# A change to a kernel

A Trainium2 kernel in raw Bass. Each change is traced through the code before it is run; then its result is given, and at the end why.

## The inputs

From the reference program:

~~~python
D_MODEL = 2048
BATCH = 1
SEQ = 256
DEPTH = 1
DEC_BATCH = 8
DEC_SEQ = 16
PAST_LEN = 512
CHUNK = 64
CONV_WIDTH = 4
RMS_EPS = 1e-6
SSM_INNER = D_MODEL
SSM_HEAD_DIM = 64
SSM_HEADS = SSM_INNER // SSM_HEAD_DIM
SSM_GROUPS = 4
SSM_HEADS_PER_GROUP = SSM_HEADS // SSM_GROUPS
SSM_STATE = 128
SSM_CONV_DIM = SSM_INNER + 2 * SSM_GROUPS * SSM_STATE
LRU_WIDTH = D_MODEL
LRU_BLOCKS = 16
LRU_BLOCK_WIDTH = LRU_WIDTH // LRU_BLOCKS
LRU_C = 8.0
N_EXPERT_GROUPS = 4
EXPERTS_PER_GROUP = 8
N_EXPERTS = N_EXPERT_GROUPS * EXPERTS_PER_GROUP
TOP_K = 2
EXPERT_FF = D_MODEL // 4
MOE_BLOCK = 256
PLE_DIM = 256
OFF_Z = SSM_INNER
OFF_XBC = OFF_Z + SSM_CONV_DIM
OFF_DT = OFF_XBC + SSM_HEADS
OFF_GY = OFF_DT + LRU_WIDTH
OFF_XL = OFF_GY + LRU_WIDTH
OFF_GM = OFF_XL + D_MODEL
IN_DIM = OFF_GM + D_MODEL
kernel_name = 'hybrid_ssd_rglru_hiermoe_stream_step'
~~~

The reference program's inputs, by name, type and shape:

~~~text
x_prompt: float32 [1, 256, 2048]
x_sample: float32 [8, 16, 2048]
state_ssm: float32 [1, 8, 32, 64, 128]
state_ssm_conv: float32 [1, 8, 3, 3072]
state_lru: float32 [1, 8, 2048]
state_lru_conv: float32 [1, 8, 3, 2048]
p_prompt: float32 [1, 1, 256, 256]
p_sample: float32 [1, 8, 16, 256]
g_mix: float32 [1, 2048]
w_in: float32 [1, 2048, 13344]
conv_m_w: float32 [1, 4, 3072]
conv_m_b: float32 [1, 3072]
dt_bias: float32 [1, 32]
a_log: float32 [1, 32]
d_skip: float32 [1, 32]
g_ssm: float32 [1, 2048]
w_out_m: float32 [1, 2048, 2048]
conv_r_w: float32 [1, 4, 2048]
conv_r_b: float32 [1, 2048]
w_lru_a: float32 [1, 16, 128, 128]
b_lru_a: float32 [1, 2048]
w_lru_x: float32 [1, 16, 128, 128]
b_lru_x: float32 [1, 2048]
lru_lambda: float32 [1, 2048]
w_out_r: float32 [1, 2048, 2048]
w_o: float32 [1, 2048, 2048]
g_ffn: float32 [1, 2048]
w_router_group: float32 [1, 2048, 4]
b_router_group: float32 [1, 4]
w_router_expert: float32 [1, 2048, 32]
b_router_expert: float32 [1, 32]
w_exp_gate: float32 [1, 32, 2048, 512]
w_exp_up: float32 [1, 32, 2048, 512]
w_exp_down: float32 [1, 32, 512, 2048]
g_ple: float32 [1, 2048]
w_ple_gate: float32 [1, 2048, 2048]
w_ple: float32 [1, 256, 2048]
g_final: float32 [2048]
~~~

## The kernel

This version passes the check below. Parts that the changes do not touch are left out, as marked.

~~~python
import concourse.bass as bass
from concourse import mybir
from contextlib import ExitStack
PARAM_DMAS, CONSTS = 12, 14
SSD_LINKS, LRU_LINKS = 50, 23
D = 2048
KC = D // 128
SEQ, NSEQ, SLEN = 256, 8, 16
T = SEQ + NSEQ * SLEN
NT = T // 128
HEADS, HP, NST, GROUPS = 32, 64, 128, 4
HPG = HEADS // GROUPS
XBC = D + 2 * GROUPS * NST
TAPS = 4
HIST = TAPS - 1
PADDED = HIST + SEQ + NSEQ * (HIST + SLEN)
CONV = PADDED - HIST
S0 = SEQ + HIST
SPAD = SLEN + HIST
OFF_Z, OFF_X = 0, D
OFF_B, OFF_C = OFF_X + D, OFF_X + D + GROUPS * NST
OFF_DT = OFF_X + XBC
OFF_GY = OFF_DT + HEADS
OFF_XL = OFF_GY + D
OFF_GM = OFF_XL + D
OFF_GR = OFF_GM + D
EG, EPG = 4, 8
NE = EG * EPG
FF = D // 4
FC = FF // 128
SLOTS = 64
PASSES = T // SLOTS
PAIRS = NE // 2
COMB = 3 * NT
PLE = 256
EPS = 1e-6
SLAB = 256
SLABF = KC * SLAB
BIG = 1.0e30
P_GMIX, P_GFFN, P_GPLE, P_GSSM = 0, 16, 32, 48
P_BA, P_BX, P_LAM, P_CB = 64, 80, 96, 112
P_CW = 152
P_CR = P_CW + TAPS * 24
P_ROWS = P_CR + TAPS * 16
NCONV = 40
C_DT, C_CUM, C_DD, C_DDF = 0, 3, 6, 9
def hybrid_stream_step(nc, a, outs, scr):
    fp32, i32, bf16 = mybir.dt.float32, mybir.dt.int32, mybir.dt.bfloat16
    ALU, ACT, AX = mybir.AluOpType, mybir.ActivationFunctionType, mybir.AxisListType
# ... lines 50 to 53 left out
    with ctx:
        arena = ctx.enter_context(nc.sbuf_tensor("arena", [128, 53200], fp32))
        banks = [ctx.enter_context(nc.psum_tensor(f"bank{i}", [128, 512], fp32)) for i in range(8)]
        def sem(name):
            return ctx.enter_context(nc.semaphore(name))
        class Region:
            def __init__(self, start, size):
                self.at, self.end = start, start + size
            def take(self, n, parts=128):
                self.at += n
                assert self.at <= self.end, (self.at, self.end)
                return arena[0:parts, self.at - n:self.at]
        def v3(ap, x):
            return ap.rearrange("p (x y) -> p x y", x=x)
        RING, RA, RY, RH, RT = 0, 6 * SLABF, 6 * SLABF + 6144, 6 * SLABF + 2 * 6144, 6 * SLABF + 3 * 6144
        slot = [arena[:, s * SLABF:(s + 1) * SLABF] for s in range(6)]
        slab = [v3(s, KC) for s in slot]
        xnT = v3(arena[:, RA:RA + 6144], KC)
        x_res = v3(arena[:, RA:RA + 6144], NT)
        Y = v3(arena[:, RY:RY + 6144], KC)
        H = v3(arena[:, RH:RH + 6144], KC)
        x_in = v3(arena[:, RH:RH + 6144], NT)
        hist_rows = arena[0:NSEQ * HIST, RY:RY + XBC + D]
        keep = Region(RT, 4040)
        ident = keep.take(128)
        ones = keep.take(128)
        before = keep.take(128)
        causal = v3(keep.take(256), 2)
        stream_of = keep.take(NSEQ)
        pcol = keep.take(384)
        convmem = v3(keep.take(NCONV * 27), NCONV)
        tokcol = v3(keep.take(10 * HEADS), 10)
        lru_h0 = v3(keep.take(128), NSEQ)
        lru_end = v3(keep.take(16 * 9), 9)
        ss_acc = keep.take(T)
        rstdB = keep.take(T)
        dskip = keep.take(KC)
        lam_c = keep.take(KC)
        sm = keep.take(256)
        iota64 = keep.take(64)
        rtail = Region(keep.at, RT + 10192 - keep.at)
        mixed = v3(rtail.take(6144), KC)
# ... lines 96 to 110 left out
        BT, CT = rh.take(T), rh.take(T)
# ... lines 112 to 114 left out
        ytmp = [rh.take(T) for _ in range(2)]
        ysq = [rh.take(T) for _ in range(2)]
        dec = rh.take(NSEQ)
        rl = Region(3 * SLABF, 3 * SLABF)
        xl, gy, lr, li, la_, lt = (v3(rl.take(4 * T), 4) for _ in range(6))
        lw = v3(slot[2][:, 0:1024], 8)
        rm = Region(3 * SLABF, SLABF)
        sg_m, sg_r, t_m, t_r = ([rm.take(T) for _ in range(2)] for _ in range(4))
        rd = Region(3 * SLABF, SLABF)
        dt4, sel = slot[5][:, 1024:1024 + T], slot[5][:, 1024 + T:1024 + T + HEADS]
        dtT, dA, cumT, ddT, dtmp, dtmp2, rmask = (rd.take(T, 32) for _ in range(7))
        ddfT = rd.take(128, 32)
        dcol = rd.take(8, 32)
        w_dt = v3(slot[5][:, 512:512 + KC * HEADS], KC)
# ... lines 129 to 144 left out
        slab_loaded = [sem("slab_loaded0"), sem("slab_loaded1")]
        side_loaded = sem("side_loaded")
        proj_done, proj_free = sem("proj_done"), sem("proj_free")
# ... lines 148 to 153 left out
        y_mm, y_free, y_done, y_act = sem("y_mm"), sem("y_free"), sem("y_done"), sem("y_act")
        st_mm, hn_done, hn_stored = sem("st_mm"), sem("hn_done"), sem("hn_stored")
        dch = sem("dch")
        l_ex = sem("l_ex")
        l_mm, l_sig, l_la, l_at, l_w, l_s, l_done = (sem("l_mm"), sem("l_sig"), sem("l_la"), sem("l_at"),
                                                     sem("l_w"), sem("l_s"), sem("l_done"))
        rs_mm, rs_ms, rs_rt = sem("rs_mm"), sem("rs_ms"), sem("rs_rt")
        mix_mm, mix_sig, mix_done = sem("mix_mm"), sem("mix_sig"), sem("mix_done")
        x_again, wo_mm, wo_done = sem("x_again"), sem("wo_mm"), sem("wo_done")
        tails_T, tails_evac, tails_stored = sem("tails_T"), sem("tails_evac"), sem("tails_stored")
        xn2T = Y
        GATE_AT, UP_AT, DOWN_AT = 2 * SLABF, 4 * SLABF, 0
        ssq = v3(sm[:, 176:176 + 8 * NT], NT)
        rr = Region(RH + 2816, 2560)
        w_r = v3(rr.take(KC * 36), KC)
        rbias = rr.take(36)
        L = v3(rr.take(NT * 36), NT)
# ... lines 171 to 204 left out
        YCUT = 1280
# ... lines 206 to 231 left out
        w_in = a["w_in"]
        def staging(n):
            return nrm[n % 3]
        def cols(w, at):
            return w[0, :, ds(at, SLAB)].rearrange("(k p) c -> p k c", p=128)
        class Chain:
            def __init__(self, eng, s):
                self.eng, self.s, self.base, self.k = eng, s, 0, 0
            def __call__(self, ins):
                self.k += 1
                ins.then_inc(self.s, 1)
                self.eng.wait_ge(self.s, self.base + self.k)
            def loop(self, i, per):
                self.start = self.base + self.k
                self.base, self.k = self.start + i * per, 0
            def end(self, trips, per):
                assert self.k == per, self.k
                self.base, self.k = self.start + trips * per, 0
        def ridx_col(k, t):
            return ridx[:, k * NT + t:k * NT + t + 1]
        def spread(ap, n):
            return ap.unsqueeze(len(ap.shape)).broadcast_to(list(ap.shape) + [n])
        def spread_mid(ap, n):
            return ap.unsqueeze(1).broadcast_to([ap.shape[0], n] + list(ap.shape[1:]))
        def streams(ap):
            return ap[:, SEQ:T].rearrange("p (b t) -> p b t", t=SLEN)
        def pstreams(ap):
            return ap[:, S0:PADDED].rearrange("p (b t) -> p b t", t=SPAD)
        lru_rows = slot[5][:, 1536:1664]
        tail_rows = arena[0:27, 4 * SLABF:4 * SLABF + NCONV * 128]
# ... lines 262 to 266 left out
        def _(sp):
# ... lines 268 to 272 left out
            def load_slab(parity, w, at, used, count):
                sp.wait_ge(used, count)
                sp.sem_inc(wait_stop, 1)
                sp.dma_start(slab[parity], cols(w, at)).then_inc(slab_loaded[parity], 16)
            def ssd_loads(g):
# ... lines 278 to 283 left out
                if isinstance(g, int):
                    sp.dma_start(w_dt, w_in[0, :, OFF_DT:OFF_DT + HEADS].rearrange("(k p) c -> p k c", p=128)).then_inc(dt_loaded, 16)
                sp.wait_ge(cum_stored, 16)
                sp.wait_ge(dt_tr, 1)
# ... lines 288 to 299 left out
            with sp.Fori(0, GROUPS) as g:
                load_slab(0, w_in, g * 512 + OFF_XL, proj_done, 8 * g + 40)
                load_slab(1, w_in, g * 512 + OFF_XL + SLAB, proj_done, 8 * g + 42)
                sp.wait_ge(proj_done, 34)
                sp.wait_ge(l_mm, 4 * g + 1)
                for n, name in enumerate(("w_lru_a", "w_lru_x")):
                    sp.dma_start(lw[:, 4 * n:4 * n + 4, :], a[name][0, ds(g * 4, 4), :, :].rearrange("n k j -> k n j")).then_inc(side_loaded, 16)
                load_slab(0, w_in, g * 512 + OFF_GY, proj_done, 8 * g + 44)
                load_slab(1, w_in, g * 512 + OFF_GY + SLAB, proj_done, 8 * g + 46)
            with sp.Fori(0, 8) as i:
                sp.wait_ge(proj_done, 72)
                load_slab(0, w_in, i * SLAB + OFF_GM, mix_mm, 8 * i + 1)
                sp.wait_ge(proj_done, 74)
                load_slab(1, a["w_out_m"], i * SLAB, mix_mm, 8 * i + 2)
                load_slab(0, w_in, i * SLAB + OFF_GR, mix_mm, 8 * i + 4)
                load_slab(1, a["w_out_r"], i * SLAB, mix_mm, 8 * i + 6)
            sp.wait_ge(mix_mm, 66)
            w_gate, w_up, w_down = (v3(arena[:, at:at + 2 * SLABF], n) for at, n in ((GATE_AT, KC), (UP_AT, KC), (DOWN_AT, FC)))
            experts = ((w_gate, "w_exp_gate"), (w_up, "w_exp_up"), (w_down, "w_exp_down"))
            def load_part(e, i):
                dst, name = experts[i]
                w = a[name][0, ds(e, 1), :, :]
                if i < 2:
                    w = w.rearrange("o (p k) c -> p (o k) c", p=128)
                else:
                    w = w.rearrange("o (h p c) d -> p (o h) c d", h=2, p=128)
                    dst = dst.rearrange("p (h c) d -> p h c d", h=2)
                sp.dma_start(dst, w).then_inc(ew_loaded[i], 16)
            def load_expert(e, n):
                for i in range(3):
                    sp.wait_ge(e_step, n * 4 + (1, 2, 4)[i])
                    load_part(e, i)
            for b in range(8):
                load_slab(b % 2, a["w_o"], b * SLAB, wo_mm, max(3 * b, 1))
                if b == 2:
                    sp.wait_ge(mix_done, KC + 2)
                    load_part(0, 0)
                if b == 3:
                    sp.wait_ge(tails_stored, 96)
                    load_part(0, 1)
# ... lines 340 to 343 left out
            with sp.Fori(1, n_pass * NE) as n:
                sp.wait_ge(comb_done, (n // NE) * COMB + COMB + 1)
                sp.sem_inc(wait_stop, 1)
                load_expert(n % NE, n)
            sp.wait_ge(e_step, n_pass * (4 * NE) + 2)
            sp.sem_inc(wait_stop, 1)
            def load_ple(i, h):
                sp.dma_start(ple_slab[i % 2][h], cols(a["w_ple_gate"], i * 512 + h * SLAB)).then_inc(pslab[2 * (i % 2) + h], 16)
            load_ple(0, 0)
            sp.dma_start(w_ple_sb, a["w_ple"][0].rearrange("(k p) c -> p k c", p=128)).then_inc(ple_in, 16)
            load_ple(0, 1)
            for h in range(2):
                sp.wait_ge(comb_done, n_pass * COMB + 1 + 3 * (h + 1))
                sp.sem_inc(wait_stop, 1)
                load_ple(1, h)
            sp.wait_ge(comb_done, n_pass * COMB + 1 + COMB)
# ... lines 360 to 370 left out
        def _(pool):
# ... lines 372 to 403 left out
            def load_h0(jj, parity):
                pool.dma_start(h0[parity], a["state_ssm"][0].rearrange("b (c h) p n -> (h p) c b n", h=2)[:, ds(jj, 1)].rearrange("q o b n -> q (o b) n")
                               ).then_inc(h0_loaded[parity], 16)
# ... lines 407 to 409 left out
            def store_h(jj, parity):
                pool.wait_ge(hn_done, jj + 2)
                pool.dma_start(ssm_s[0].rearrange("b (c h) p n -> (h p) c b n", h=2)[:, ds(jj, 1)].rearrange("q o b n -> q (o b) n"),
                               h0[parity]).then_inc(hn_stored, 16)
                pool.wait_ge(hn_stored, jj * 16 + 16)
            with pool.Fori(0, KC // 2 - 1) as i:
                for j in range(2):
                    store_h(2 * i + j, j)
                    load_h0(2 * i + j + 2, j)
            for jj in (KC - 2, KC - 1):
                store_h(jj, jj % 2)
            pool.wait_ge(mix_mm, 4 * KC + 2)
            pool.wait_ge(tails_T, 11)
            for t in range(NT):
                src = a["x_prompt"][0, t * 128:(t + 1) * 128, :] if t < 2 else a["x_sample"].rearrange("b s d -> (b s) d")
                pool.dma_start(x_res[:, t, :], src).then_inc(x_again, 16)
            for t in range(NT):
                src = a["p_prompt"][0, 0, t * 128:(t + 1) * 128, :] if t < 2 else a["p_sample"][0].rearrange("b s d -> (b s) d")
                pool.dma_start(p_in[:, t, :], src).then_inc(p_loaded, 16)
            pool.dma_start(w_r[:, :, 0:EG], a["w_router_group"][0].rearrange("(k p) c -> p k c", p=128)).then_inc(router_in, 16)
            pool.dma_start(w_r[:, :, EG:36], a["w_router_expert"][0].rearrange("(k p) c -> p k c", p=128)).then_inc(router_in, 16)
# ... lines 431 to 439 left out
            with pool.Fori(0, n_pass) as p:
# ... lines 441 to 443 left out
                for n in range(2 * NT):
                    if n == 0:
                        pool.wait_ge(comb_done, p * COMB + COMB + 1)
                        pool.sem_inc(wait_stop, 1)
                    pool.indirect_dma_start(out=cg[n], out_offset=None, in_=y_d[:, :],
                                            in_offset=bass.IndirectOffsetOnAxis(ap=ridx_col(n % 2, n // 2), axis=0)).then_inc(comb_in[n], 16)
        @block.scalar
        def _(act):
            A = nc.scalar.activation
# ... lines 453 to 459 left out
            def rows(src, at, count):
                done = 0
                while done < count:
                    r = at + done
                    m = min(count - done, 128 - r % 128)
                    act.dma_start(prow[r % 128:r % 128 + m, r // 128, :], src[done:done + m, :]).then_inc(params_in, 16)
                    done += m
                    nonlocal n
                    n += 1
# ... lines 469 to 471 left out
            def square_tile(n, src, to):
                A(to, src, ACT.Square, accum_out=sm[:, ss_c + n:ss_c + n + 1]).then_inc(n_sq, 1)
                act.wait_ge(n_ms, n + 1)
                A(sm[:, rt_c + n:rt_c + n + 1], sm[:, ms_c + n:ms_c + n + 1], ACT.Sqrt).then_inc(n_rt, 1)
# ... lines 476 to 491 left out
            def to_padded(n, nconv, m):
                act.wait_ge(proj_done, n + 3)
                act.wait_ge(conv_done, nconv + 1)
                bank, r = banks[m % 2], raw[m % 2]
                A(r[:, HIST:S0], bank[:, 0:SEQ], ACT.Copy)
                A(pstreams(r)[:, :, HIST:SPAD], streams(bank[:, 0:T]), ACT.Copy).then_inc(proj_free, 1)
            def history():
                for b in range(2):
                    act.wait_ge(hist_T, b + 1)
                    A(convmem[:, 20 * b:20 * b + 20, HIST:27], v3(banks[6 + b][:, 0:480], 20), ACT.Copy).then_inc(hist_evac, 1)
                act.wait_ge(hist_T, 3)
                A(lru_h0, v3(banks[3][:, 0:128], NSEQ), ACT.Copy).then_inc(hist_evac, 1)
# ... lines 504 to 517 left out
            def ssd_group(g):
                first = isinstance(g, int)
                conv_out = [BT, CT] + [xsT[:, j, :] for j in range(4)]
                def silu(m):
                    act.wait_ge(conv_done, 6 * g + m + 3)
                    c = acc[m % 2]
                    A(conv_out[m][:, 0:SEQ], c[:, 0:SEQ], ACT.Silu)
                    A(streams(conv_out[m]), pstreams(c)[:, :, 0:SLEN], ACT.Silu).then_inc(silu_done, 1)
# ... lines 526 to 549 left out
                for j in range(4):
# ... lines 551 to 555 left out
                    A(ysq[j % 2], ytmp[j % 2], ACT.Square)
                    A(Y[:, 4 * g + j, :], ytmp[j % 2], ACT.Identity, scale=pcol[:, ds(4 * g + j + P_GSSM, 1)]).then_inc(y_act, 1)
            ssd_group(0)
            with act.Fori(1, GROUPS) as g:
                ssd_group(g)
            with act.Fori(0, GROUPS) as g:
                for m in range(4):
                    to_padded(8 * g + m + 40, 4 * g + m + 24, m)
                act.wait_ge(l_done, g + 1)
                for m in range(4, 8):
                    act.wait_ge(proj_done, 8 * g + m + 43)
                    A(gy[:, m - 4, :], banks[m % 2][:, 0:T], ACT.Gelu_apprx_tanh).then_inc(proj_free, 1)
                for m in range(4):
                    act.wait_ge(l_mm, 4 * g + m + 2)
                    b = 2 + 2 * (m % 2)
                    A(lr[:, m, :], banks[b][:, 0:T], ACT.Sigmoid, bias=pcol[:, ds(4 * g + m + P_BA, 1)])
                    A(li[:, m, :], banks[b + 1][:, 0:T], ACT.Sigmoid, bias=pcol[:, ds(4 * g + m + P_BX, 1)]).then_inc(l_sig, 1)
                act.wait_ge(l_la, g + 1)
                A(lr, la_, ACT.Exp).then_inc(l_ex, 1)
                A(lt, la_, ACT.Tanh).then_inc(l_at, 1)
                act.wait_ge(l_w, g + 1)
                A(la_, lt, ACT.Sqrt, scale=-1.0).then_inc(l_s, 1)
            act.wait_ge(rs_ms, 1)
            A(rstdB, rstdB, ACT.Sqrt).then_inc(rs_rt, 1)
            act.wait_ge(l_done, GROUPS + 1)
            with act.Fori(0, 8) as i:
                for src, dst in ((0, sg_m), (2, sg_r)):
                    for cc in range(2):
                        act.wait_ge(mix_mm, 8 * i + 2 * src + cc + 3)
                        act.wait_ge(mix_done, 2 * i + cc + 1)
                        A(dst[cc], banks[2 * src + cc][:, 0:T], ACT.Sigmoid).then_inc(mix_sig, 1)
            for q in range(10):
                act.wait_ge(tails_T, q + 1)
                A(tail_rows[:, 512 * q:512 * q + 512], banks[4 + q % 2][0:27, :], ACT.Copy).then_inc(tails_evac, 1)
            act.wait_ge(tails_T, 11)
            A(sm[0:16, 0:128], banks[4][0:16, 0:128], ACT.Copy).then_inc(tails_evac, 1)
            A(lru_rows, banks[4][:, 128:256], ACT.Copy).then_inc(tails_evac, 1)
            act.wait_ge(tails_evac, 12)
            act.dma_start(sconv_p[0, 0], tail_rows[0:3, 0:XBC]).then_inc(tails_stored, 16)
            act.dma_start(lconv_p[0, 0], tail_rows[0:3, XBC:XBC + D]).then_inc(tails_stored, 16)
            act.dma_start(sconv_s[0].rearrange("b k c -> (b k) c"), tail_rows[3:27, 0:XBC]).then_inc(tails_stored, 16)
            act.dma_start(lconv_s[0].rearrange("b k c -> (b k) c"), tail_rows[3:27, XBC:XBC + D]).then_inc(tails_stored, 16)
            act.dma_start(lru_p[0, 0].rearrange("(c p) -> c p", p=128), sm[0:16, 0:128]).then_inc(tails_stored, 16)
            act.dma_start(lru_s[0].rearrange("b (c p) -> (b c) p", p=128), lru_rows).then_inc(tails_stored, 16)
            def x_columns(b):
                act.wait_ge(wo_done, 3 * b + 3)
                for t in range(NT):
                    if b:
                        act.wait_ge(x_sq, 3 * (b - 1) + t + 1)
                    A(xtok[2][:, t * SLAB:(t + 1) * SLAB], x_res[:, t, b * SLAB:(b + 1) * SLAB], ACT.Square,
                      accum_out=ssq[:, t, b:b + 1]).then_inc(x_sq, 1)
                for c in range(2):
                    k = 2 * b + c
                    act.wait_ge(xT_tr, k + 1)
                    A(xn2T[:, k, :], banks[4 + c][:, 0:T], ACT.Identity, scale=pcol[:, P_GFFN + k:P_GFFN + k + 1]).then_inc(xT_evac, 1)
            act.wait_ge(p_T, 1)
            A(pT[:, 0, :], banks[6][:, 0:T], ACT.Copy).then_inc(p_evac, 1)
            A(pT[:, 1, :], banks[3][:, 0:T], ACT.Copy).then_inc(p_evac, 1)
            for b in range(8):
                x_columns(b)
# ... lines 616 to 630 left out
            with act.Fori(0, n_pass) as p:
                act.wait_ge(comb_done, p * COMB + COMB + 1)
                with act.Fori(0, PAIRS) as q:
                    for x in range(2):
                        E = p * NE + 2 * q + x
# ... lines 636 to 686 left out
        def _(dve):
            V = nc.vector
            link = Chain(dve, dch)
            TT, TS, STT = V.tensor_tensor, V.tensor_scalar, V.scalar_tensor_tensor
# ... lines 691 to 698 left out
            def norm_stats(n):
                dve.wait_ge(n_sq, n + 1)
                TS(sm[:, ms_c + n:ms_c + n + 1], sm[:, ss_c + n:ss_c + n + 1], 1.0 / D, EPS, ALU.mult, ALU.add).then_inc(n_ms, 1)
                dve.wait_ge(n_rt, n + 1)
                V.reciprocal(sm[:, rstd_c + n:rstd_c + n + 1], sm[:, rt_c + n:rt_c + n + 1]).then_inc(n_rc, 1)
            def norm_scale(n, src, to):
                dve.wait_ge(n_rc, n + 1)
                TS(to, src, sm[:, rstd_c + n:rstd_c + n + 1], None, ALU.mult).then_inc(n_scaled, 1)
            def norm_evict(n, gain, dst, t):
                for b in range(4):
                    dve.wait_ge(n_tr, 4 * n + b + 1)
                    TT(dst[:, 4 * b:4 * b + 4, t * 128:(t + 1) * 128], v3(banks[b][:, :], 4),
                       spread(pcol[:, gain + 4 * b:gain + 4 * b + 4], 128), ALU.mult).then_inc(n_evac, 1)
# ... lines 712 to 849 left out
            with dve.Fori(0, GROUPS) as g:
# ... lines 851 to 875 left out
                dve.wait_ge(proj_free, 8 * g + 8 + 40 + 2)
                TT(H[:, ds(4 * g, 4), :], la_, gy, ALU.mult).then_inc(l_done, 1)
                link.end(GROUPS, LRU_LINKS)
            dve.wait_ge(rs_mm, 1)
            TS(rstdB, banks[6][:, 0:T], 1.0 / D, EPS, ALU.mult, ALU.add).then_inc(rs_ms, 1)
            dve.wait_ge(rs_rt, 1)
            link(V.reciprocal(rstdB, rstdB))
            with dve.Fori(0, 8) as i:
                link.loop(i, 6)
                for cc in range(2):
                    dve.wait_ge(mix_mm, 8 * i + 2 + cc + 3)
                    link(TT(t_m[cc], rstdB, banks[2 + cc][:, 0:T], ALU.mult))
                    dve.wait_ge(mix_sig, 4 * i + cc + 1)
                    link(TT(t_m[cc], t_m[cc], sg_m[cc], ALU.mult))
                for cc in range(2):
                    dve.wait_ge(mix_mm, 8 * i + 6 + cc + 3)
                    dve.wait_ge(mix_sig, 4 * i + 2 + cc + 1)
                    link(TT(t_r[cc], sg_r[cc], banks[6 + cc][:, 0:T], ALU.mult))
                    TT(mixed[:, 2 * i + cc, :], t_m[cc], t_r[cc], ALU.add).then_inc(mix_done, 1)
                link.end(8, 6)
            dve.wait_ge(x_again, 16 * NT)
            for b in range(8):
                for t in range(NT):
                    dve.wait_ge(wo_mm, 3 * b + t + 4)
                    xr = x_res[:, t, b * SLAB:(b + 1) * SLAB]
                    TT(xr, xr, banks[t][:, 0:SLAB], ALU.add).then_inc(wo_done, 1)
            R = lambda c: rcol[:, c, :]
            dve.wait_ge(x_sq, 8 * NT)
# ... lines 904 to 915 left out
            link(V.tensor_reduce(R(0), gl, AX.X, ALU.max))
            TT(ge, gl, spread(R(0), EG), ALU.subtract).then_inc(r_lt, 1)
            link(TT(goh, gl, spread(R(0), EG), ALU.is_equal))
            link(TT(goh, goh, spread_mid(ir32[:, 0:EG], NT), ALU.mult))
# ... lines 920 to 926 left out
            def first_of(oh, vals, top, cand):
                link(TT(oh, vals, spread(top, NE), ALU.is_equal))
                link(TT(oh, oh, spread_mid(ir32, NT), ALU.mult))
                link(V.tensor_reduce(cand, oh, AX.X, ALU.max))
                link(TT(oh, oh, spread(cand, NE), ALU.is_equal))
# ... lines 932 to 937 left out
            def next_pick(q):
                for t in range(NT):
                    last = TT(pick[:, t, :].rearrange("p (e s) -> p e s", s=SLOTS),
                              spread(rankm[:, t, ds(q * 2, 2)] if not isinstance(q, int) else rankm[:, t, 2 * q:2 * q + 2], SLOTS),
                              spread_mid(iota64, 2), ALU.is_equal)
                last.then_inc(pick_ready, 1)
            def xe_columns(n, b):
                dve.wait_ge(xe_tr, n * 4 + b + 2)
                TT(xe[:, 4 * b:4 * b + 4, :], v3(banks[4 + b % 2][:, :], 4),
                   spread(gffn_p[:, 4 * b:4 * b + 4], 128), ALU.mult).then_inc(xe_evac, 1)
# ... lines 948 to 981 left out
            with dve.Fori(0, n_pass) as p:
# ... lines 983 to 992 left out
                def expert_pair(q):
                    next_pick((q + 1) % PAIRS)
                    for x in range(2):
                        E = p * NE + 2 * q + x
# ... lines 997 to 1026 left out
            for u, (i, t, h) in enumerate(units):
# ... lines 1028 to 1033 left out
                xr = x_res[:, t, at:at + SLAB]
                TT(gsig[u % 2], gsig[u % 2], banks[4 + u % 4][:, SLAB:2 * SLAB], ALU.mult).then_inc(ple_step, 1)
                dve.wait_ge(ple_step, u + 1)
                TT(xr, xr, gsig[u % 2], ALU.add).then_inc(ple_done, 1)
# ... lines 1038 to 1040 left out
                if (i, h) == (3, 1):
# ... lines 1042 to 1046 left out
                    dve.wait_ge(f_rc, t + 1)
                    TS(yfin[t][:, 0:YCUT], yfin[t][:, 0:YCUT], f_rstd[:, t:t + 1], None, ALU.mult).then_inc(f_ok, 1)
        @block.tensor
        def _(pe):
            mm, tr = nc.tensor.matmul, nc.tensor.transpose
            pe.sem_inc(proj_done, 2)
            for started in (y_mm, l_mm, xe_tr):
                pe.sem_inc(started, 1)
            pe.sem_inc(mix_mm, 2)
            pe.sem_inc(wo_mm, 3)
            pe.sem_inc(e_step, 4)
            pe.wait_ge(consts_ready, CONSTS)
            pe.wait_ge(gmix_in, 16)
            tr(banks[6][:, 0:16], prow[0:16, 0, :], ident[0:16, 0:16]).then_inc(ptr_done, 1)
            def norm_T(n, src):
                pe.wait_ge(n_scaled, n + 1)
                for b in range(4):
                    pe.wait_ge(n_evac, 4 * n + b + 1)
                    for q in range(4):
                        last = tr(banks[b][:, 128 * q:128 * q + 128], src[:, (4 * b + q) * 128:(4 * b + q + 1) * 128], ident)
                    last.then_inc(n_tr, 1)
            for t in range(NT):
                norm_T(t, staging(t))
            def history_and_params():
                pe.wait_ge(hist_in, 16 * 3)
                for b in range(2):
                    for c in range(20):
                        last = tr(banks[6 + b][:, 24 * c:24 * c + 24], hist_rows[:, (20 * b + c) * 128:(20 * b + c + 1) * 128], ident[0:24, 0:24])
                    last.then_inc(hist_T, 1)
                tr(banks[3][:, 0:128], sm[:, 0:128], ident).then_inc(hist_T, 1)
                pe.wait_ge(params_in, 16 * PARAM_DMAS)
                for b in range(3):
                    last = tr(banks[2][:, 128 * b:128 * b + 128], prow[:, b, :], ident)
                last.then_inc(ptr_done, 1)
            def dt_partial():
                pe.wait_ge(dt_loaded, 16)
                for k in range(KC // 4):
                    for j in range(4):
                        last = mm(banks[4][32 * j:32 * j + HEADS, 0:T], w_dt[:, 4 * k + j, :], xnT[:, 4 * k + j, :],
                                  start=(k == 0), stop=(k == KC // 4 - 1))
                last.then_inc(dt_part, 1)
            def dt_sum():
                pe.wait_ge(dt_sel, 2)
                mm(banks[5][0:HEADS, 0:T], sel, dt4, start=True, stop=True).then_inc(dt_done, 1)
            def dt_columns():
                pe.wait_ge(dt_step, 5)
                for n, (src, t) in enumerate([(dtT, 0), (dtT, 1), (dtT, 2), (cumT, 0), (cumT, 1), (cumT, 2),
                                              (ddT, 0), (ddT, 1), (ddT, 2), (ddfT, 0)]):
                    last = tr(banks[5][:, 32 * n:32 * n + 32], src[:, t * 128:(t + 1) * 128], ident[0:32, 0:32])
                last.then_inc(dt_tr, 1)
            def ssd_group(g):
                opening = {0: history_and_params, 1: dt_partial, 2: dt_sum, 4: dt_columns} if isinstance(g, int) else {}
                def group_slab(m, w):
                    for c in range(2):
                        pe.wait_ge(proj_free, 10 * g + m + c + 1)
                        for k in range(KC):
                            last = mm(banks[(m + c) % 2][:, 0:T], w[:, k, c * 128:(c + 1) * 128], xnT[:, k, :],
                                      start=(k == 0), stop=(k == KC - 1))
                        last.then_inc(proj_done, 1)
                        if m + c in opening:
                            opening[m + c]()
# ... lines 1108 to 1168 left out
            with pe.Fori(0, GROUPS) as g:
                for s in range(4):
                    pe.wait_ge(slab_loaded[s % 2], 32 * g + (s // 2) * 16 + 128 + 16)
                    for c in range(2):
                        m = 2 * s + c
                        pe.wait_ge(proj_free, 8 * g + m + 41)
                        for k in range(KC):
                            last = mm(banks[m % 2][:, 0:T], slab[s % 2][:, k, c * 128:(c + 1) * 128], xnT[:, k, :],
                                      start=(k == 0), stop=(k == KC - 1))
                        last.then_inc(proj_done, 1)
                pe.wait_ge(side_loaded, 32 * g + 128 + 32)
                pe.wait_ge(conv_done, 4 * g + 24 + 4 + 2)
                pe.wait_ge(h0T_evac, KC)
                pe.wait_ge(hn_done, KC + 1)
                for m in range(4):
                    pe.wait_ge(l_sig, 4 * g + m + 1)
                    b = 2 + 2 * (m % 2)
                    mm(banks[b][:, 0:T], lw[:, m, :], xl[:, m, :], start=True, stop=True)
                    mm(banks[b + 1][:, 0:T], lw[:, 4 + m, :], xl[:, m, :], start=True, stop=True).then_inc(l_mm, 1)
            mm(banks[6][:, 0:T], ones, ss_acc, start=True, stop=True).then_inc(rs_mm, 1)
            pe.wait_ge(proj_free, 72 + 2)
            with pe.Fori(0, 8) as i:
                for s, rhs in enumerate((xnT, Y, xnT, H)):
                    if s == 1:
                        pe.wait_ge(l_sig, KC + 2)
                        pe.wait_ge(y_act, KC)
                    if s == 3:
                        pe.wait_ge(l_done, GROUPS + 1)
                        pe.wait_ge(rs_ms, 1)
                    pe.wait_ge(slab_loaded[s % 2], 32 * i + (s // 2) * 16 + 256 + 16)
                    for cc in range(2):
                        pe.wait_ge(mix_done, 2 * i + cc + 1)
                        for k in range(KC):
                            last = mm(banks[2 * s + cc][:, 0:T], slab[s % 2][:, k, cc * 128:(cc + 1) * 128], rhs[:, k, :],
                                      start=(k == 0), stop=(k == KC - 1))
                        last.then_inc(mix_mm, 1)
            pe.wait_ge(mix_sig, 32)
            for q in range(10):
                if q >= 2:
                    pe.wait_ge(tails_evac, q - 1)
                for r in range(4):
                    last = tr(banks[4 + q % 2][0:27, r * 128:(r + 1) * 128], convmem[:, 4 * q + r, :], ident)
                last.then_inc(tails_T, 1)
            pe.wait_ge(tails_evac, 9)
            tr(banks[4][0:16, 0:128], lru_end[:, 0, :], ident)
            tr(banks[4][:, 128:256], lru_end[:, 1:9, :], ident).then_inc(tails_T, 1)
            pe.wait_ge(mix_done, KC + 2)
            pe.wait_ge(tails_evac, 12)
            def x_transposes(b):
                pe.wait_ge(wo_done, 3 * b + 3)
                for c in range(2):
                    k = 2 * b + c
                    if k >= 2:
                        pe.wait_ge(xT_evac, k - 1)
                    for t in range(NT):
                        last = tr(banks[4 + c][:, t * 128:(t + 1) * 128], x_res[:, t, k * 128:(k + 1) * 128], ident)
                    last.then_inc(xT_tr, 1)
            def logits(b):
                for k in (2 * b, 2 * b + 1):
                    pe.wait_ge(xT_evac, k + 1)
                    last = mm(banks[7][0:36, 0:T], w_r[:, k, :], xn2T[:, k, :], start=(k == 0), stop=(k == KC - 1))
                return last
            for b in range(8):
                pe.wait_ge(slab_loaded[b % 2], 512 + 16 * (b // 2) + 16)
                for t in range(NT):
                    if b:
# ... lines 1235 to 1267 left out
            def pick_tokens(n):
                pe.wait_ge(pick_ready, n + 1)
                for b in range(4):
                    pe.wait_ge(xe_evac, n * 4 + b + 1)
                    for q4 in range(4):
                        for t in range(NT):
                            last = mm(banks[4 + b % 2][:, q4 * 128:(q4 + 1) * 128], xtok[t][:, (4 * b + q4) * 128:(4 * b + q4 + 1) * 128],
                                      pick[:, t, :], start=(t == 0), stop=(t == NT - 1))
                    last.then_inc(xe_tr, 1)
# ... lines 1277 to 1280 left out
            with pe.Fori(0, n_pass) as p:
                with pe.Fori(0, PAIRS) as q:
                    for x in range(2):
                        E = p * NE + 2 * q + x
# ... lines 1285 to 1309 left out
            def tile_transposes(t):
                for half in range(2):
                    pe.wait_ge(comb_done, n_pass * COMB + 3 * t + 3 + half)
                    pe.sem_inc(wait_stop, 1)
                    for b in (2 * half, 2 * half + 1):
                        if t:
                            pe.wait_ge(xp_evac, 4 * (t - 1) + b + 1)
                        for q in range(4):
                            k = 4 * b + q
                            last = tr(banks[b][:, q * 128:(q + 1) * 128], x_res[:, t, k * 128:(k + 1) * 128], ident)
                        last.then_inc(xp_tr, 1)
# ... lines 1321 to 1337 left out
_INS = ['x_prompt', 'x_sample', 'state_ssm', 'state_ssm_conv', 'state_lru', 'state_lru_conv', 'p_prompt', 'p_sample',
# ... lines 1339 to 1342 left out
_OUTS = [(1, SEQ, D), (NSEQ, SLEN, D),
         (1, 1, HEADS, HP, NST), (1, 1, HIST, XBC), (1, 1, D), (1, 1, HIST, D),
         (1, NSEQ, HEADS, HP, NST), (1, NSEQ, HIST, XBC), (1, NSEQ, D), (1, NSEQ, HIST, D)]
def kernel(**inputs):
# ... lines 1347 to 1353 left out
    for name in _INS:
        x = _np.ascontiguousarray(inputs[name])
        arrays[f"in_{name}_dram"] = x
        ins[name] = nc.dram_tensor(f"in_{name}_dram", x.shape, _mybir.dt.from_np(x.dtype), kind="ExternalInput").ap()
    outs = [nc.dram_tensor(f"out_{i}_dram", s, f32, kind="ExternalOutput").ap() for i, s in enumerate(_OUTS)]
    scratch = [nc.dram_tensor(n, s, f32).ap() for n, s in
# ... lines 1360 to 1364 left out
~~~

## The check

Each version is built for the chip and then run in the instruction-level simulator with its race detector on. The run must end, and the outputs must be finite and agree with the reference within bounds. A version can fail by a data race, a semaphore race, a deadlock, NaN or inf, wrong values, a read of memory that it has not written, or a refusal by the build. The simulator fills memory that was never written with NaN and refuses most reads of bytes that still belong to an earlier tile.

## Change 1, to the kernel above

~~~diff
--- before.py
+++ after.py
@@ -83,6 +83,7 @@
         pcol = keep.take(384)
         convmem = v3(keep.take(NCONV * 27), NCONV)
         tokcol = v3(keep.take(10 * HEADS), 10)
+        lru_h0_at = keep.at
         lru_h0 = v3(keep.take(128), NSEQ)
         lru_end = v3(keep.take(16 * 9), 9)
         ss_acc = keep.take(T)
@@ -118,8 +119,24 @@
         rl = Region(3 * SLABF, 3 * SLABF)
         xl, gy, lr, li, la_, lt = (v3(rl.take(4 * T), 4) for _ in range(6))
         lw = v3(slot[2][:, 0:1024], 8)
-        rm = Region(3 * SLABF, SLABF)
-        sg_m, sg_r, t_m, t_r = ([rm.take(T) for _ in range(2)] for _ in range(4))
+        HK, HT, NP = KC // 2, T // 2, 7
+        MIX = [("w_in", OFF_GM, "w_out_m", 0), ("w_in", OFF_GR, "w_out_r", 0)]
+        SLABS = 32
+        QUAD = HK * HT
+        def quad(at):
+            return v3(arena[:, at:at + QUAD], HK)
+        def halves(m):
+            return [[m[:, k * HK:(k + 1) * HK, t * HT:(t + 1) * HT] for t in range(2)] for k in range(2)]
+        y2, y3, y4 = quad(9216), quad(9216 + QUAD), quad(21504)
+        x3, x2, x4 = quad(23040), quad(12288), quad(12288 + QUAD)
+        sums = [[v3(arena[:, 15360 + (3 * b + i) * 1024:15360 + (3 * b + i + 1) * 1024], HK) for i in range(3)] for b in range(2)]
+        sg = [arena[:, 8192 + c * T:8192 + (c + 1) * T] for c in range(2)]
+        spare = tokcol.rearrange("p a b -> p (a b)")
+        p1, u2 = spare[:, 0:HT], arena[:, lru_h0_at - HT + 128:lru_h0_at + 128]
+        u3, p5 = ss_acc[:, 0:HT], ss_acc[:, HT:T]
+        u4 = arena[:, 8192 + 2 * T:8192 + 2 * T + HT]
+        def product_bank(w, n):
+            return banks[(NP * (w - 1) + n + 2) % 8][:, 0:HT]
         rd = Region(3 * SLABF, SLABF)
         dt4, sel = slot[5][:, 1024:1024 + T], slot[5][:, 1024 + T:1024 + T + HEADS]
         dtT, dA, cumT, ddT, dtmp, dtmp2, rmask = (rd.take(T, 32) for _ in range(7))
@@ -159,6 +176,8 @@
                                                      sem("l_w"), sem("l_s"), sem("l_done"))
         rs_mm, rs_ms, rs_rt = sem("rs_mm"), sem("rs_ms"), sem("rs_rt")
         mix_mm, mix_sig, mix_done = sem("mix_mm"), sem("mix_sig"), sem("mix_done")
+        w_sums, part_out, part_read, quads_done, t_ready, mixch = (sem("w_sums"), sem("part_out"), sem("part_read"),
+                                                                   sem("quads_done"), sem("t_ready"), sem("mixch"))
         x_again, wo_mm, wo_done = sem("x_again"), sem("wo_mm"), sem("wo_done")
         tails_T, tails_evac, tails_stored = sem("tails_T"), sem("tails_evac"), sem("tails_stored")
         xn2T = Y
@@ -306,14 +325,14 @@
                     sp.dma_start(lw[:, 4 * n:4 * n + 4, :], a[name][0, ds(g * 4, 4), :, :].rearrange("n k j -> k n j")).then_inc(side_loaded, 16)
                 load_slab(0, w_in, g * 512 + OFF_GY, proj_done, 8 * g + 44)
                 load_slab(1, w_in, g * 512 + OFF_GY + SLAB, proj_done, 8 * g + 46)
-            with sp.Fori(0, 8) as i:
-                sp.wait_ge(proj_done, 72)
-                load_slab(0, w_in, i * SLAB + OFF_GM, mix_mm, 8 * i + 1)
-                sp.wait_ge(proj_done, 74)
-                load_slab(1, a["w_out_m"], i * SLAB, mix_mm, 8 * i + 2)
-                load_slab(0, w_in, i * SLAB + OFF_GR, mix_mm, 8 * i + 4)
-                load_slab(1, a["w_out_r"], i * SLAB, mix_mm, 8 * i + 6)
-            sp.wait_ge(mix_mm, 66)
+            for w in range(SLABS):
+                gate, gate_at, out, _ = MIX[w // 16]
+                i = (w % 16) // 2
+                if w < 2:
+                    sp.wait_ge(proj_done, 72 + 2 * w)
+                else:
+                    sp.wait_ge(mix_mm, 2 + NP * (w - 2))
+                sp.dma_start(slab[w % 2], cols(a[out], i * SLAB) if w % 2 else cols(a[gate], gate_at + i * SLAB)).then_inc(slab_loaded[w % 2], 16)
             w_gate, w_up, w_down = (v3(arena[:, at:at + 2 * SLABF], n) for at, n in ((GATE_AT, KC), (UP_AT, KC), (DOWN_AT, FC)))
             experts = ((w_gate, "w_exp_gate"), (w_up, "w_exp_up"), (w_down, "w_exp_down"))
             def load_part(e, i):
@@ -330,6 +349,8 @@
                     sp.wait_ge(e_step, n * 4 + (1, 2, 4)[i])
                     load_part(e, i)
             for b in range(8):
+                if b < 2:
+                    sp.wait_ge(mix_mm, 2 + NP * (SLABS - 2 + b))
                 load_slab(b % 2, a["w_o"], b * SLAB, wo_mm, max(3 * b, 1))
                 if b == 2:
                     sp.wait_ge(mix_done, KC + 2)
@@ -418,7 +439,28 @@
                     load_h0(2 * i + j + 2, j)
             for jj in (KC - 2, KC - 1):
                 store_h(jj, jj % 2)
-            pool.wait_ge(mix_mm, 4 * KC + 2)
+            sub = nc.gpsimd.tensor_tensor
+            def second_operands(m, q2, q3, q4, at, part):
+                (b11, b12), (b21, b22) = halves(m)
+                if part != 1:
+                    sub(q3, b22, b12, ALU.subtract).then_inc(t_ready, 1)
+                if part != 0:
+                    pool.wait_ge(t_ready, at + 1)
+                    sub(b12, b12, b11, ALU.subtract).then_inc(t_ready, 1)
+                    pool.wait_ge(t_ready, at + 2)
+                    sub(q2, b22, b12, ALU.subtract).then_inc(t_ready, 1)
+                    pool.wait_ge(t_ready, at + 3)
+                    sub(q4, b21, q2, ALU.subtract).then_inc(t_ready, 1)
+            pool.wait_ge(y_act, KC)
+            pool.wait_ge(hn_stored, 16 * KC)
+            second_operands(Y, y2, y3, y4, 0, None)
+            second_operands(xnT, x2, x3, x4, 4, 0)
+            pool.wait_ge(mix_mm, 2)
+            pool.wait_ge(l_done, GROUPS + 1)
+            second_operands(xnT, x2, x3, x4, 4, 1)
+            pool.wait_ge(mix_mm, 2 + NP * 15)
+            second_operands(H, y2, y3, y4, 8, None)
+            pool.wait_ge(mix_mm, 2 + NP * (SLABS - 1))
             pool.wait_ge(tails_T, 11)
             for t in range(NT):
                 src = a["x_prompt"][0, t * 128:(t + 1) * 128, :] if t < 2 else a["x_sample"].rearrange("b s d -> (b s) d")
@@ -578,18 +620,25 @@
             act.wait_ge(rs_ms, 1)
             A(rstdB, rstdB, ACT.Sqrt).then_inc(rs_rt, 1)
             act.wait_ge(l_done, GROUPS + 1)
-            with act.Fori(0, 8) as i:
-                for src, dst in ((0, sg_m), (2, sg_r)):
-                    for cc in range(2):
-                        act.wait_ge(mix_mm, 8 * i + 2 * src + cc + 3)
-                        act.wait_ge(mix_done, 2 * i + cc + 1)
-                        A(dst[cc], banks[2 * src + cc][:, 0:T], ACT.Sigmoid).then_inc(mix_sig, 1)
+            for cc in range(2):
+                act.wait_ge(mix_mm, cc + 1)
+                last = A(sg[cc], banks[cc][:, 0:T], ACT.Sigmoid)
+            last.then_inc(mix_sig, 1)
+            for w in range(1, SLABS):
+                act.wait_ge(quads_done, w - 1)
+                for n, dst in enumerate((p1, p5)):
+                    act.wait_ge(mix_mm, 2 + NP * (w - 1) + n + 1)
+                    A(dst, product_bank(w, n), ACT.Copy).then_inc(part_out, 1)
+                if w % 2 == 0:
+                    act.wait_ge(quads_done, w)
+                    A(sg[0], sg[0], ACT.Sigmoid)
+                    A(sg[1], sg[1], ACT.Sigmoid).then_inc(mix_sig, 1)
             for q in range(10):
                 act.wait_ge(tails_T, q + 1)
-                A(tail_rows[:, 512 * q:512 * q + 512], banks[4 + q % 2][0:27, :], ACT.Copy).then_inc(tails_evac, 1)
+                A(tail_rows[:, 512 * q:512 * q + 512], banks[6 + q % 2][0:27, :], ACT.Copy).then_inc(tails_evac, 1)
             act.wait_ge(tails_T, 11)
-            A(sm[0:16, 0:128], banks[4][0:16, 0:128], ACT.Copy).then_inc(tails_evac, 1)
-            A(lru_rows, banks[4][:, 128:256], ACT.Copy).then_inc(tails_evac, 1)
+            A(sm[0:16, 0:128], banks[6][0:16, 0:128], ACT.Copy).then_inc(tails_evac, 1)
+            A(lru_rows, banks[6][:, 128:256], ACT.Copy).then_inc(tails_evac, 1)
             act.wait_ge(tails_evac, 12)
             act.dma_start(sconv_p[0, 0], tail_rows[0:3, 0:XBC]).then_inc(tails_stored, 16)
             act.dma_start(lconv_p[0, 0], tail_rows[0:3, XBC:XBC + D]).then_inc(tails_stored, 16)
@@ -880,19 +929,61 @@
             TS(rstdB, banks[6][:, 0:T], 1.0 / D, EPS, ALU.mult, ALU.add).then_inc(rs_ms, 1)
             dve.wait_ge(rs_rt, 1)
             link(V.reciprocal(rstdB, rstdB))
-            with dve.Fori(0, 8) as i:
-                link.loop(i, 6)
-                for cc in range(2):
-                    dve.wait_ge(mix_mm, 8 * i + 2 + cc + 3)
-                    link(TT(t_m[cc], rstdB, banks[2 + cc][:, 0:T], ALU.mult))
-                    dve.wait_ge(mix_sig, 4 * i + cc + 1)
-                    link(TT(t_m[cc], t_m[cc], sg_m[cc], ALU.mult))
-                for cc in range(2):
-                    dve.wait_ge(mix_mm, 8 * i + 6 + cc + 3)
-                    dve.wait_ge(mix_sig, 4 * i + 2 + cc + 1)
-                    link(TT(t_r[cc], sg_r[cc], banks[6 + cc][:, 0:T], ALU.mult))
-                    TT(mixed[:, 2 * i + cc, :], t_m[cc], t_r[cc], ALU.add).then_inc(mix_done, 1)
-                link.end(8, 6)
+            xlink = Chain(dve, mixch)
+            def slab_sums(w):
+                s1, s2, s4 = sums[w % 2]
+                (a11, a21), (a12, a22) = [[slab[w % 2][:, k * HK:(k + 1) * HK, n * 128:(n + 1) * 128] for n in range(2)] for k in range(2)]
+                dve.wait_ge(slab_loaded[w % 2], 256 + 16 * (w // 2) + 16)
+                if w > 2:
+                    dve.wait_ge(mix_mm, 2 + NP * (w - 2))
+                at = 4 * (w - 1)
+                TT(s1, a21, a22, ALU.add).then_inc(w_sums, 1)
+                dve.wait_ge(w_sums, at + 1)
+                TT(s2, s1, a11, ALU.subtract).then_inc(w_sums, 1)
+                dve.wait_ge(w_sums, at + 2)
+                TT(s4, a12, s2, ALU.subtract).then_inc(w_sums, 1)
+                TT(a21, a11, a21, ALU.subtract).then_inc(w_sums, 1)
+            def quadrants(w):
+                k = 2 * ((w % 16) // 2)
+                lo, hi = slice(0, HT), slice(HT, T)
+                gate = w % 2 == 0
+                if not gate:
+                    dve.wait_ge(mix_sig, (w + 1) // 2)
+                    if w < 16:
+                        TT(sg[0], sg[0], rstdB, ALU.mult)
+                        xlink(TT(sg[1], sg[1], rstdB, ALU.mult))
+                def read(n, dst, other):
+                    dve.wait_ge(mix_mm, 2 + NP * (w - 1) + n + 1)
+                    TT(dst, other, product_bank(w, n), ALU.add).then_inc(part_read, 1)
+                    dve.wait_ge(part_read, 5 * (w - 1) + n - 1)
+                def put(c, half, value):
+                    dst = mixed[:, k + c, half]
+                    if w < 16:
+                        return TT(dst, value, sg[c][:, half], ALU.mult)
+                    xlink(TT(value, value, sg[c][:, half], ALU.mult))
+                    return TT(dst, dst, value, ALU.add)
+                dve.wait_ge(part_out, 2 * (w - 1) + 2)
+                read(2, u2, p1)
+                xlink(TT(u4, u2, p5, ALU.add))
+                read(3, sg[0][:, hi] if gate else u4, u4)
+                read(4, u3, u2)
+                xlink(TT(sg[1][:, hi] if gate else p5, u3, p5, ALU.add))
+                if not gate:
+                    put(0, hi, u4)
+                    put(1, hi, p5)
+                read(5, sg[0][:, lo] if gate else p1, p1)
+                if not gate:
+                    put(0, lo, p1)
+                read(6, sg[1][:, lo] if gate else u3, u3)
+                if not gate:
+                    put(1, lo, u3).then_inc(mix_done, 1)
+                    dve.wait_ge(mix_done, 2 + (w + 1) // 2)
+                dve.sem_inc(quads_done, 1)
+            slab_sums(1)
+            for w in range(1, SLABS):
+                if w + 1 < SLABS:
+                    slab_sums(w + 1)
+                quadrants(w)
             dve.wait_ge(x_again, 16 * NT)
             for b in range(8):
                 for t in range(NT):
@@ -1052,7 +1143,6 @@
             pe.sem_inc(proj_done, 2)
             for started in (y_mm, l_mm, xe_tr):
                 pe.sem_inc(started, 1)
-            pe.sem_inc(mix_mm, 2)
             pe.sem_inc(wo_mm, 3)
             pe.sem_inc(e_step, 4)
             pe.wait_ge(consts_ready, CONSTS)
@@ -1187,31 +1277,58 @@
                     mm(banks[b + 1][:, 0:T], lw[:, 4 + m, :], xl[:, m, :], start=True, stop=True).then_inc(l_mm, 1)
             mm(banks[6][:, 0:T], ones, ss_acc, start=True, stop=True).then_inc(rs_mm, 1)
             pe.wait_ge(proj_free, 72 + 2)
-            with pe.Fori(0, 8) as i:
-                for s, rhs in enumerate((xnT, Y, xnT, H)):
-                    if s == 1:
-                        pe.wait_ge(l_sig, KC + 2)
-                        pe.wait_ge(y_act, KC)
-                    if s == 3:
-                        pe.wait_ge(l_done, GROUPS + 1)
-                        pe.wait_ge(rs_ms, 1)
-                    pe.wait_ge(slab_loaded[s % 2], 32 * i + (s // 2) * 16 + 256 + 16)
-                    for cc in range(2):
-                        pe.wait_ge(mix_done, 2 * i + cc + 1)
-                        for k in range(KC):
-                            last = mm(banks[2 * s + cc][:, 0:T], slab[s % 2][:, k, cc * 128:(cc + 1) * 128], rhs[:, k, :],
-                                      start=(k == 0), stop=(k == KC - 1))
-                        last.then_inc(mix_mm, 1)
-            pe.wait_ge(mix_sig, 32)
+            pe.wait_ge(slab_loaded[0], 256 + 16)
+            for cc in range(2):
+                for k in range(KC):
+                    last = mm(banks[cc][:, 0:T], slab[0][:, k, cc * 128:(cc + 1) * 128], xnT[:, k, :], start=(k == 0), stop=(k == KC - 1))
+                last.then_inc(mix_mm, 1)
+            def product(w, n, stationary, moving):
+                if w * NP + n >= NP + 8:
+                    used = (w - 1, n - 1) if n else (w - 2, NP - 1)
+                    if used[1] < 2:
+                        pe.wait_ge(part_out, 2 * (used[0] - 1) + used[1] + 1)
+                    else:
+                        pe.wait_ge(part_read, 5 * (used[0] - 1) + used[1] - 1)
+                bank = product_bank(w, n)
+                for k in range(HK):
+                    last = mm(bank, stationary[:, k, :], moving[:, k, :], start=(k == 0), stop=(k == HK - 1))
+                last.then_inc(mix_mm, 1)
+            pe.wait_ge(l_sig, KC + 2)
+            pe.wait_ge(y_act, KC)
+            pe.wait_ge(rs_ms, 1)
+            for w in range(1, SLABS):
+                s1, s2, s4 = sums[w % 2]
+                (a11, a21), (a12, a22) = [[slab[w % 2][:, k * HK:(k + 1) * HK, n * 128:(n + 1) * 128] for n in range(2)] for k in range(2)]
+                rhs, (q2, q3, q4) = (xnT, (x2, x3, x4)) if w % 2 == 0 else (Y if w < 16 else H, (y2, y3, y4))
+                (b11, b12), (b21, b22) = halves(rhs)
+                if w == 17:
+                    pe.wait_ge(l_done, GROUPS + 1)
+                pe.wait_ge(slab_loaded[w % 2], 256 + 16 * (w // 2) + 16)
+                pe.wait_ge(t_ready, 4 if w == 1 else 8 if w < 17 else 12)
+                if w == 1:
+                    pe.wait_ge(mix_sig, 1)
+                at = 4 * (w - 1)
+                product(w, 0, a11, b11)
+                pe.wait_ge(w_sums, at + 1)
+                product(w, 1, s1, b12)
+                pe.wait_ge(w_sums, at + 2)
+                product(w, 2, s2, q2)
+                pe.wait_ge(w_sums, at + 3)
+                product(w, 3, s4, b22)
+                pe.wait_ge(w_sums, at + 4)
+                product(w, 4, a21, q3)
+                product(w, 5, a12, b21)
+                product(w, 6, a22, q4)
+            pe.wait_ge(rs_ms, 1)
             for q in range(10):
                 if q >= 2:
                     pe.wait_ge(tails_evac, q - 1)
                 for r in range(4):
-                    last = tr(banks[4 + q % 2][0:27, r * 128:(r + 1) * 128], convmem[:, 4 * q + r, :], ident)
+                    last = tr(banks[6 + q % 2][0:27, r * 128:(r + 1) * 128], convmem[:, 4 * q + r, :], ident)
                 last.then_inc(tails_T, 1)
             pe.wait_ge(tails_evac, 9)
-            tr(banks[4][0:16, 0:128], lru_end[:, 0, :], ident)
-            tr(banks[4][:, 128:256], lru_end[:, 1:9, :], ident).then_inc(tails_T, 1)
+            tr(banks[6][0:16, 0:128], lru_end[:, 0, :], ident)
+            tr(banks[6][:, 128:256], lru_end[:, 1:9, :], ident).then_inc(tails_T, 1)
             pe.wait_ge(mix_done, KC + 2)
             pe.wait_ge(tails_evac, 12)
             def x_transposes(b):
~~~

### Trace

1. The hunks in order.
- `lru_h0_at` records the offset after `tokcol`.
- Buffers: `rm` tiles go. In come y2/y3/y4, x2/x3/x4, `sums`, `sg`, p1, u2, u3, p5, u4 and `product_bank`.
- Semaphores `w_sums`, `part_out`, `part_read`, `quads_done`, `t_ready` and `mixch` are added.
- SP: 32 unrolled slab loads paced by `mix_mm`, and an extra wait for the first two `w_o` slabs.
- Pool: subtractions forming the moving operands, and a new wait before the `x_res` loads.
- Act: first sigmoids, p1/p5 copies, later sigmoids; tail copies move from banks 4/5 to 6/7.
- DVE: `slab_sums` and `quadrants` replace the loop.
- PE: the initial `mix_mm` increment goes, seven products per slab replace four full ones, tail transposes move to banks 6/7, and `wait_ge(mix_sig, 32)` becomes `wait_ge(rs_ms, 1)`.

2. Addresses, with SLABF=4096, T=384, HT=192, QUAD=1536. lw is 8192..9216; sg is 8192..8960; u4 is 8960..9152. y2 is 9216..10752 and y3 10752..12288. x2 is 12288..13824 and x4 13824..15360. The sums are 15360..21504, y4 21504..23040, and x3 23040..24576, which ends where `xnT` starts. No two of the mix buffers overlap. LRU's six tiles cover 12288..21504. Pool writes x2/x4 only after `l_done` reaches GROUPS+1, and DVE writes the sums after its own LRU work. y2, y3, y4 and x3 are written earlier, outside lw and the LRU tiles. Other tenants of slots 2 and 5 are in omitted lines.

3. Small buffers. `tokcol` has 320 columns; p1 takes 0..192 and u2 starts at column 256, ending with `lru_h0`. They are disjoint. u3 and p5 split `ss_acc`, whose PE reader is the `rs_mm` matmul. Act waits `rs_ms` and DVE waits `rs_mm` before they write there.

4. Is the algebra right? n=0 gives P1=a11·b11. n=1 gives s1·(b12−b11). n=2 gives s2·q2. n=3 gives s4·b22. n=4 gives (a11−a21)·(b22−old b12). n=5 gives a12·b21. n=6 gives a22·(b21−q2), the negative of the usual product, so adding it is correct. Outputs: u4+P3 goes to rows 0/hi, u3+p5 to rows 1/hi, p1+P2 to rows 0/lo, and u3+n6 to rows 1/lo. These are the four Winograd quadrants. q3 is taken before b12 is overwritten, and the in-place change of `xnT` waits for `mix_mm` 2, after the full w=0 products.

5. Pool counts. Y gives `t_ready` 1..4, x3 gives 5, the rest of x gives 6..8, and H gives 9..12. Inner waits are at+1, at+2, at+3, so each dependent Pool read waits for its producer. PE asks 4 at w=1, 8 at w=2..16, and 12 from w=17. H waits for `mix_mm` 2+7·15=107, the end of w=15, before replacing Y's operands. The counts match.

6. Slab pacing. SP loads w=2 after `mix_mm` 2, w=3 after 9, w=16 after 100, and w=31 after 205. Each value is the end of product set w−2. `slab_sums(w)` waits for the load and the same count, so its sum buffers are free as well. For w=31 the load target is 256+240+16=512, which fits the later `w_o` base of 512. PE waits for all four sums before a21 is used in place.

7. Can the loop lock? DVE runs `slab_sums(w+1)` before `quadrants(w)`. It needs products through w−1, which `quadrants(w-1)` has already consumed. At w=16 Act copies p1 and p5, DVE finishes the gate, `quads_done` becomes 16, and Act's sigmoids raise `mix_sig` to 9, the value w=17 asks. At w=31 the wait is 16, and 1+15 increments supply it. `mix_done` adds 16 to the starting 2 implied by the old waits, and reaches 18. No cycle appears. The first `act.wait_ge(quads_done, 0)` is already met; the documented memcpy loop starts with the same kind of wait.

8. Sequencer increment. `dve.sem_inc(quads_done, 1)` would not itself prove completion. Before it, a gate waits for `part_read` 5(w−1)+5, and a non-gate waits for `mix_done`. DVE is a strict FIFO, so earlier operations are covered too.

9. Bank reuse inside the loop. With s=7(w−1)+n, the bank is (s+2)%8. Reuse is by s−8, which is (w−1,n−1), or (w−2,6) for n=0. The condition `w * NP + n >= NP + 8` is s≥8. For w=2,n=1 (s=8, bank 2) the wait is `part_out` 1, the evacuation of s=0. For w=17,n=3 it asks `part_read` 5·15+1=76, the read of (16,2). Banks 0/1 are first reused at s=6,7, after `mix_sig` 1. Inside the loop every reuse is guarded.

10. Bank reuse after the loop. At w=31, s is 210..216, and the banks for n=0..6 are 4,5,6,7,0,1,2. So (31,2) lies in bank 6 and (31,3) in bank 7. Their readers are DVE's `read(2, u2, p1)` and `read(3, ...)`, which signal `part_read` 151 and 152.

11. What holds PE before it writes these banks again? Next comes `pe.wait_ge(rs_ms, 1)`, met long before. Then q=0 writes `banks[6 + q % 2][0:27, ...]` and q=1 writes bank 7, with `tails_evac` waited only for q≥2. The last product waits are for set 30: (31,6) asks `part_read` 5·29+4=149, the read of (30,5). Nothing on PE waits for 151 or 152. `pe.wait_ge(mix_done, KC + 2)` comes after all the tail transposes.

12. Could another chain order them? PE's q=0 inputs are `convmem` and `ident`. Act's tail copies follow its own part copies of banks 4/5 and do not wait for DVE's final reads; they also come after q=0. `t_ready` and `slab_loaded` do not depend on those reads. The pair DVE-read/PE-write on bank 6, partitions 0..26, is therefore unordered, and bank 7 likewise. The Trainium skill's PSUM page says two engines on one bank and quadrant must be guarded by semaphore, and that a simultaneous access is a collision error. The removed `mix_sig` 32 wait has no equivalent here, since `rs_ms` protects only the old norm sum.

13. Remaining overlays. The `x_res` loads wait for `mix_mm` 219. The gate-expert load waits for `mix_done` 18. The up-expert load waits for `tails_stored` 96. The `w_o` slabs wait for 212 and 219. Tail rows over the sums are written after PE has finished its products. These close.

14. Weighing. The loop's arithmetic, counts and bank rotation hold. The exit leaves banks 6 and 7 without an edge from DVE's last reads to PE's tail transposes. That missing edge exists on every schedule, though corrupted values depend on timing. The forecast is a data race on PSUM; the main uncertainty is the omitted tenants of early-written slots.

Verdict before the run: it fails with a data race (chance of passing: 6 in 100).

### Result

The version failed with a data race.

~~~text
PsumBankConflict: PSUM bank conflict (core 0): PE WRITE(bank6) and the earlier DVE READ(bank6) both use PSUM bank 6, partitions 0-31, and nothing orders them: the earlier instruction is DVE instruction #1119 and engine PE is only synchronized with DVE instructions through #1117.
Prior Instruction I-4246 : DVE TensorTensor wait:S[mix_mm]>=215 out=[dt.float32@arena_set+45376:[[53200, 128], [1, 192]]] in=[dt.float32@arena_set+45120:[[53200, 128], [1, 192]], dt.float32@bank6_set:[[512, 128], [1, 192]]] op=AluOpType.add  update:S[part_read]++1
Current Instruction I-8086 :  PE Matmult wait:S[rs_ms]>=1 out=[dt.float32@bank6_set:[[512, 27], [1, 128]]] in=[dt.float32@arena_set+43008:[[53200, 128], [1, 128]], dt.float32@arena_set+44040:[[53200, 128], [1, 27]]] start_tensor_calc=True stop_tensor_calc=True is_transpose=True tile_size=(128, 32) tile_position=(0, 0) 
~~~

## Trying a fix

Steps 10 to 12 found this fault. The earlier DVE instruction #1119, waiting `mix_mm`>=215 = 2+7·30+3, is (31,2)'s bank6 read, raising `part_read` to 151. The PE write with `rs_ms`>=1 is tail transpose q=0. Bank7's read raises 152, so PE needs 152 first.

~~~diff
--- before.py
+++ after.py
@@ -1320,5 +1320,5 @@
                 product(w, 5, a12, b21)
                 product(w, 6, a22, q4)
-            pe.wait_ge(rs_ms, 1)
+            pe.wait_ge(part_read, 5 * (SLABS - 2) + 2)
             for q in range(10):
                 if q >= 2:
~~~

`5 * (SLABS - 2) + 2` is 152: the bank6 and bank7 reads of w=31 are then complete before q=0 and q=1. The later increments 153 to 155 come from the same engine in order, and those reads use banks 0, 1 and 2. DVE needs no tail transpose to reach 152, so no cycle arises. The first `rs_ms` wait stays before the product loop. The risk left is a fault hidden behind this one, likely in left-out overlays. Chance of passing: 82 in 100.

The patched version passed the check.

The run confirms that waiting for 152 closes the reported fault and that the version ends with right outputs under the check; it was not run on a chip. The bank 7 half of the wait was never tested alone, since the failing run stopped at bank 6. The patch cures the fault. It orders slightly more than the fault needs: the q=0 transposes, which 151 would release, now also wait for the bank 7 read.

## Why change 1 failed

The deciding rule, from the Trainium skill's PSUM page, is that two engines on one bank and quadrant need a semaphore between them. Before the change the tails used banks 4/5, whose last readers were Act's sigmoids, and `pe.wait_ge(mix_sig, 32)` covered them. A chip would be exposed too: the page gives a collision error and wrong read data for overlapping accesses, and an early transpose would overwrite an unread product.

The trace in hindsight. The forecast was right. Steps 10 and 11 decided it, by working out the banks of the last trip and how far PE's last wait on DVE's reads reached. Step 1 miscounts one thing: the old loop made two full products per slab, one for each `cc`, so seven products, each with half the `k` steps and half the columns, replace two full ones, not four. The slip does not touch the forecast.

Step 2 left the other tenants of slots 2 and 5 to omitted lines, although `dt4`, `sel` and `lru_rows`, which share columns with y4, are printed, and step 7 took the starting `mix_done` of 2 from the old waits. The patched version keeps those parts unchanged, so the doubts about early-written quads, counts and deadlock are settled for the check. Its tails stay in banks 6 and 7, and its one wait also covers the bank 7 twin of step 12.

To carry over. When a rotating PSUM bank scheme replaces a fixed one, compute which banks the last trip leaves and who reads them. Then check that the first write to each of those banks after the loop is ordered after those reads, by a wait on a semaphore the readers raise or through a chain of waits, and not by a wait already met before the loop.
